# A change to a kernel

A Trainium2 kernel in raw Bass. Each change is traced through the code before it is run; then its result is given, and at the end why.

## The inputs

From the reference program:

~~~python
D_MODEL = 1024
BATCH = 1
SEQ = 256
DEPTH = 2
GRID_W = 64
CTX_LEN = 256
W_CONV = D_MODEL
W_LRU = D_MODEL
W_EVEN = W_CONV + W_LRU
N_LRU_HEADS = 8
LRU_HEAD_DIM = W_LRU // N_LRU_HEADS
CONV_WIDTH = 31
CONV_PAD = (15, 15)
SHORT_CONV_WIDTH = 4
SHORT_CONV_PAD = (2, 1)
LRU_C = 8.0
W_POOL = 2 * D_MODEL
POOL_WINDOWS = (2, 4, 8, 16)
N_POOL_GROUPS = len(POOL_WINDOWS)
POOL_GROUP_DIM = W_POOL // N_POOL_GROUPS
N_EVEN = (DEPTH + 1) // 2
N_ODD = DEPTH // 2
RMS_EPS = 1e-6
LN_EPS = 1e-5
DEPTH_2 = 1
A_HEADS = 4
A_DK = 128
A_DV = 128
A_KW = A_HEADS * A_DK
A_VW = A_HEADS * A_DV
A_CHUNK = 64
B_GROUPS = 4
B_GW = 128
B_W = B_GROUPS * B_GW
B_CHUNK = 2 * GRID_W
D_FF = -(-8 * D_MODEL // (3 * 256)) * 256
N_MOD = 6
EPS = 1e-6
CTX_STATE_COLS = 2 * A_KW + A_VW
IN_COLS = 3 * A_KW + 2 * A_VW + 2 * B_W + 2 * D_MODEL
_drawn_inputs = setup_inputs
def setup_inputs(seed=0):
    out = dict(first_inputs(seed))
    for name, value in second_inputs(seed + 1).items():
        if name != "x":
            out[name + "_2"] = value
    return out
def setup_inputs(seed=0):
    import zlib
    import numpy as np
    out = dict(_drawn_inputs(seed))
    spreads = {}
    factors = {'ev_conv_b': 8.0,
     'ev_ln_g': 5.793,
     'ev_ln_b': 21.59,
     'ev_b_r': 40.606,
     'ev_b_i': 21.451,
     'od_scale': 3.235,
     'ctx_2': 7.93,
     'c_ctx_2': 8.0,
     'b_mod_2': 5.358,
     'g_norm_a_2': 5.222,
     'ln_v_g_2': 8.0,
     'ln_v_b_2': 60.59,
     'b_s_2': 4.482}
    for name, (base, spread) in spreads.items():
        noise = np.random.default_rng([zlib.crc32(name.encode()), seed]).standard_normal(out[name].shape)
        drawn = base * np.exp(spread * noise) if base else spread * noise
        out[name] = __import__('jax').numpy.asarray(drawn.astype(out[name].dtype))
    for name, factor in factors.items():
        out[name] = (out[name] * factor).astype(out[name].dtype)
    return out
~~~

## The kernel

This version passes the check below. Parts that the changes do not touch are left out, as marked.

~~~python
from contextlib import ExitStack
import numpy as np
import concourse.bass as bass
from concourse import mybir
F32 = mybir.dt.float32
F32R = mybir.dt.float32r
I32 = mybir.dt.int32
ALU = mybir.AluOpType
ACT = mybir.ActivationFunctionType
P = 128
D = 1024
T = 256
KT = D // P
RING = 6
BANKS = 4
EPS6, EPS5 = 1e-6, 1e-5
EPS = 1e-6
GRID_W = 64
CONV_TAPS = 31
CONV_LEFT = CONV_TAPS // 2
SCONV_TAPS = 4
SCONV_LEFT = 2
WINDOWS = (2, 4, 8, 16)
HEADS = 4
CHUNK = 64
CHUNKS = T // CHUNK
FF = 2816
FT = FF // P
QUADS = (CONV_TAPS + 1) // 4
# ... lines 30 to 50 left out
ORDER = tiles_in_order()
TILE = {key: n for n, key in enumerate(ORDER)}
NTILES = len(ORDER)
# ... lines 54 to 71 left out
PLACE = psum_groups()
SPLIT_NAMES = ("xb", "va", "vg", "ga", "gb", "ya", "yb", "ou", "og", "oa", "ob", "f", "i", "q", "u", "v", "o", "ga2", "gb2", "pa", "pb", "wo", "ua", "ub",
               "d0", "d1", "d2")
HALVED = [n for n, key in enumerate(ORDER) if key[0] in SPLIT_NAMES]
NTH = {n: i for i, n in enumerate(HALVED)}
HI_RING = 6
MOD_TILES = KT + 3 * KT + 6 * KT
MOD_SLOTS = 4
MOD_ORDER = list(range(MOD_TILES // MOD_SLOTS))
MOD_AT = {g: n for n, g in enumerate(MOD_ORDER)}
PARAMS = [
# ... lines 83 to 87 left out
COL = {}
# ... lines 89 to 92 left out
NCOLS = _n
CONSTS = [("ones", T), ("restart_f", T), ("restart_b", T), ("inv_count", len(WINDOWS) * GRID_W)]
CON = {}
# ... lines 96 to 99 left out
NCONS = _n
class Steps:
    def __init__(self, eng, sem):
        self.eng, self.sem, self.n = eng, sem, 0
    def do(self, ins):
        ins.then_inc(self.sem, 1)
        self.n = self.n + 1
        return self.n
    def sync(self, n=None):
        self.eng.wait_ge(self.sem, self.n if n is None else n)
def build(nc, ins, out):
    with ExitStack() as ctx:
        base = nc.sbuf_base + (-nc.sbuf_base) % 32
        def at(name, kib, shape, dt=F32):
            return nc.alloc_sbuf_tensor_at(name, [P] + shape, dt, offset=base + int(kib * 1024))
        def sem(name):
            return ctx.enter_context(nc.semaphore(name))
        raw = [at(f"raw{j}", 4 * j, [8, P]) for j in range(RING)]
        w_lo = [at(f"w_lo{j}", 4 * j, [8, P], F32R) for j in range(RING)]
        w_hi = [at(f"w_hi{j}", 4 * RING + 4 * j, [8, P], F32R) for j in range(HI_RING)]
        modw = [at(f"modw{j}", 48 + 4 * j, [D]) for j in range(MOD_SLOTS)]
        c_row = at("c_row", 64, [3, D])
        gb2 = at("gb2", 68, [KT, T])
        lnv = at("lnv", 68, [4, T])
        asq = [at("asq0", 64, [2, 2 * T]), at("asq1", 72, [2, 2 * T])]
        x = at("x", 76, [KT, T])
        cols = at("cols", 84, [P + NCOLS])
        con = at("con", 87, [NCONS])
        mod = at("mod", 91, [MOD_TILES])
        mod_c = at("mod_c", 91.375, [2 * KT])
        b1 = at("b1", 91.5, [KT])
        pick = at("pick", 91.5625, [2])
        small = at("small", 91.75, [448])
        ones = at("ones_p", 93.5, [P])[:]
        W = 94
        ident = cols[:, 0:P]
        def col(name, n=0, k=1):
            return cols[:, P + COL[name] + n:P + COL[name] + n + k]
        used = [0]
        def columns(n):
            used[0] += n
            assert used[0] <= 448
            return small[:, used[0] - n:used[0]]
        m0 = [at(f"m0_{k}", kib, [KT, 2 * P]) for k, kib in enumerate((48, 56, W, W + 8, W + 48, W + 56, W + 64, W + 96.25))]
        mrow = [at(f"mrow{j}", W + 109.25 + j, [2 * P]) for j in range(2)]
        cc = at("cc", W + 108.25, [KT, 32])
        ctxT = at("ctxT", W + 72, [KT, T])
        xs = at("xs", W + 80, [KT, T])
        sq0 = at("sq0", W + 88, [KT, T])
        t0 = at("t0", W + 104.25, [2, T])
        h_hi = at("h_hi", W + 16, [2, KT, T], F32R)
        h_lo = at("h_lo", W + 32, [2, KT, T], F32R)
        XW = T + SCONV_TAPS
        rs = at("rs", W + 106.25, [2, T])
        ga = at("ga", W, [KT, T])
        ya_hi = at("ya_hi", W, [KT, T], F32R)
        conv = at("conv", W + 8, [KT, T])
        UW = T + CONV_TAPS + 1
        RW = T + CONV_TAPS - 3
        shifts = [at("shifts0", W + 16, [4, RW]), at("shifts1", W + 32, [4, RW])]
        sg = at("sg", W + 20.5, [3, T])
        upad = at("upad", W + 36.5, [3, UW])
        lnsq = at("lnsq", W + 16, [KT, T])
        lnt = at("lnt", W + 32, [5, T])
        gb = at("gb", W + 16, [KT, T])
        yb_hi = at("yb_hi", W + 24, [KT, T], F32R)
        yb_lo = at("yb_lo", W + 40, [KT, T], F32R)
        ya_lo = at("ya_lo", W + 48, [KT, T], F32R)
        LB = 4
        PAIR_BUF = (0, 2, 0, 2)
        la = at("la", W + 48, [LB, 2, 2 * T])
        lr = at("lr", W + 64, [LB, 2, 2 * T])
        li = at("li", W + 96.25, [LB, 2, 2 * T])
        stmp = at("stmp", W + 72, [4, 2, T])
        xpad = at("xpad", W + 80, [KT, 2, XW])
        sq1 = at("sq1", W + 8, [KT, T])
        t1 = at("t1", W + 56, [KT, T])
        dump = at("dump", W + 8, [D])
        PW = GRID_W + 16
        ROWS = T // GRID_W
        opad = at("opad", W + 16, [16, ROWS, PW])
        og = at("og", W + 36, [16, T])
        d_in = at("d_in", W + 52, [16, T])
        win = [at("win0", W + 68, [16, PW]), at("win1", W + 73, [16, PW])]
        y_hi = at("y_hi", W + 78, [16, T], F32R)
        vr1 = at("vr1", W + 94, [T])
        h1_hi = at("h1_hi", W + 97.25, [KT, T], F32R)
        h1_lo = at("h1_lo", W + 105.25, [KT, T], F32R)
        y_lo = at("y_lo", W + 97.25, [16, T], F32R)
        yt = at("yt", W + 8, [4, 2, T])
        ctx2T = at("ctx2T", W, [KT, T])
        sqc = at("sqc", W + 16, [KT, T])
        sqx = at("sqx", W + 68, [KT, T])
        sq2 = at("sq2", W + 24, [KT, T])
        vr = at("vr", W + 32, [4, T])
        t2 = at("t2", W + 68, [KT, T])
        h2o_hi = at("h2o_hi", W + 36, [KT, T], F32R)
        h2o_lo = at("h2o_lo", W + 44, [KT, T], F32R)
        h2c_hi = at("h2c_hi", W + 52, [KT, T], F32R)
        h2c_lo = at("h2c_lo", W + 60, [KT, T], F32R)
        Lg = at("Lg", W, [2, HEADS, 2, T])
        Kk = at("Kk", W + 16, [2, HEADS, 2, T])
        kdT = at("kdT", W + 32, [HEADS, 2, P])
        u2 = at("u2", W + 52, [HEADS, T])
        v2 = at("v2", W + 56, [HEADS, T])
        St = at("St", W + 60, [CHUNKS, HEADS, P])
        tq = at("tq", W + 68, [HEADS, T])
        qi = at("qi", W + 72, [HEADS, T])
        ki = at("ki", W + 76, [HEADS, T])
        V = at("V", W + 80, [HEADS, 2, T])
        q = at("q", W + 88, [HEADS, T])
        og2 = at("og2", W + 92, [HEADS, T])
        vtok = at("vtok", W + 96.25, [2, 2, HEADS, P])
        wsT = at("wsT", W + 104.25, [HEADS, P])
        bsr = at("bsr", W + 106.25, [HEADS * P])
        sc = at("sc", W + 108.25, [HEADS * 2, P])
        tri = at("tri", W + 112.25, [2, P], I32)
        vn = at("vn", W + 80, [HEADS, T])
        vsq = at("vsq", W + 84, [HEADS, T])
        ga2 = at("ga2", W, [KT, T])
        vt = at("vt", W + 16, [2, HEADS, P])
        ob = at("ob", W + 20, [HEADS, T])
        osq = at("osq", W + 68, [HEADS, T])
        ors = at("ors", W + 72, [HEADS, T])
        o1 = at("o1", W + 76, [HEADS, T])
        oa_hi, oa_lo = at("oa_hi", W + 80, [HEADS, T], F32R), at("oa_lo", W + 84, [HEADS, T], F32R)
        ob_hi, ob_lo = at("ob_hi", W + 24, [HEADS, T], F32R), at("ob_lo", W + 28, [HEADS, T], F32R)
        m_hi, m_lo = at("m_hi", W + 60, [KT, T], F32R), at("m_lo", W + 88, [KT, T], F32R)
        mt = at("mt", W + 96.25, [2, 2, 2, T])
        sq4 = at("sq4", W, [KT, T])
        t4 = at("t4", W + 8, [KT, T])
        h3_hi, h3_lo = at("h3_hi", W + 16, [KT, T], F32R), at("h3_lo", W + 24, [KT, T], F32R)
        ff_hi, ff_lo = at("ff_hi", W + 32, [FT, T], F32R), at("ff_lo", W + 54, [FT, T], F32R)
        v4 = at("v4", W + 76, [2, T])
        sa = at("sa", W + 78, [4, T])
        ff = at("ff", W + 82, [4, T])
        sq5 = at("sq5", W, [KT, T])
        ps = [ctx.enter_context(nc.psum_tensor(f"ps{j}", [P, 2 * T], F32)) for j in range(BANKS)]
        px = [ctx.enter_context(nc.psum_tensor(f"px{j}", [P, 2 * T], F32)) for j in range(4)]
        raw_in = [sem(f"raw_in{j}") for j in range(RING)]
        w_hi_ready, w_lo_ready = sem("w_hi_ready"), sem("w_lo_ready")
        tile_done = sem("tile_done")
        ps_free = [sem(f"ps_free{j}") for j in range(BANKS)]
        mod0_in = [sem(f"mod0_in{n}") for n in range(KT)]
        modw_in = [sem(f"modw_in{j}") for j in range(MOD_SLOTS)]
        modw_used = [sem(f"modw_used{j}") for j in range(MOD_SLOTS)]
        in_cc, in_con, in_x, in_ctx, in_crow = (sem(n) for n in ("in_cc", "in_con", "in_x", "in_ctx", "in_crow"))
        in_crow2 = sem("in_crow2")
        xn_ready = sem("xn_ready")
        modc_ready = sem("modc_ready")
        pre_ready = sem("pre_ready")
        act_hi = sem("act_hi")
        h0_hi = sem("h0_hi")
        y_rounded, y_ready, ff_ready = sem("y_rounded"), sem("y_ready"), sem("ff_ready")
        h0_ready = sem("h0_ready")
        pre0_ready, pick_ready = sem("pre0_ready"), sem("pick_ready")
        xpad_clear, tap_ready = sem("xpad_clear"), sem("tap_ready")
        h_ready = sem("h_ready")
        u_ready = sem("u_ready")
        ga_ready = sem("ga_ready")
        shifts_in = [sem(f"shifts_in{j}") for j in range(2)]
        ya_raw, ya_rounded, ya_ready = sem("ya_raw"), sem("ya_rounded"), sem("ya_ready")
        yb_raw, yb_rounded, yb_ready = sem("yb_raw"), sem("yb_rounded"), sem("yb_ready")
        d_ready, oa_ready, ob_ready, m_ready = sem("d_ready"), sem("oa_ready"), sem("ob_ready"), sem("m_ready")
        cc_ready = sem("cc_ready")
        crow_ready = sem("crow_ready")
        pool_step, added = sem("pool_step"), sem("added")
        sq_ready = sem("sq_ready")
        stat_done = sem("stat_done")
        var_ready = sem("var_ready")
        sd_ready = sem("sd_ready")
        cc_clear, in_con2 = sem("cc_clear"), sem("in_con2")
        mod0_rows = sem("mod0_rows")
        mod0_out = sem("mod0_out")
        mod0_done = sem("mod0_done")
        softplus_in = sem("softplus_in")
        softplus_ex = sem("softplus_ex")
        lru_cols = sem("lru_cols")
        gates_pe = sem("gates_pe")
        gates_out = sem("gates_out")
        exp_ready = sem("exp_ready")
        tanh_ready = sem("tanh_ready")
        prod_ready = sem("prod_ready")
        root_ready = sem("root_ready")
        lru_free = sem("lru_free")
        pads_ready = sem("pads_ready")
        in_ctx2, in_sgu = sem("in_ctx2"), sem("in_sgu")
        lb_in, lb_ex = sem("lb_in"), sem("lb_ex")
        fk = sem("fk")
        logf = sem("logf")
# ... lines 290 to 314 left out
        def psum_of(name, t):
            return ps[PLACE[(name, t)][0]]
        def emptied(eng, name, t):
            bank, before = PLACE[(name, t)]
            eng.wait_ge(ps_free[bank], before + 1)
        def free_of(name, t):
            return ps_free[PLACE[(name, t)][0]]
# ... lines 322 to 327 left out
            def mod0(k):
                sp.dma_start(m0[k][:], ins["mod0_w"][k]).then_inc(mod0_in[k], 16)
            def weights(first, end):
                for n in range(first, end):
                    if n >= RING:
                        sp.wait_ge(tile_done, n - RING + 1)
                    sp.dma_start(raw[n % RING][:], ins["stream"][n]).then_inc(raw_in[n % RING], 16)
# ... lines 335 to 361 left out
        def _(pool):
            def loads(n):
                j, t = n % MOD_SLOTS, MOD_ORDER[n // MOD_SLOTS] * MOD_SLOTS + n % MOD_SLOTS
                if n >= MOD_SLOTS:
                    pool.wait_ge(modw_used[j], n // MOD_SLOTS)
                elif n == 0:
                    pool.wait_ge(mod0_in[KT - 1], 16)
                    pool.wait_ge(mod0_rows, 2)
                pool.dma_start(modw[j][:], ins["mod_w"][t]).then_inc(modw_in[j], 16)
            def shifted_copies(t):
                emptied(pool, "va", t)
                if t >= 2:
                    pool.wait_ge(tile_done, TILE[("cv", t - 2)] + 1)
                for g in range(4):
                    for d in range(4):
                        pool.dma_start(shifts[t % 2][32 * d:32 * d + 32, g, :],
                                       upad[32 * g:32 * g + 32, t % 3, d:d + RW]).then_inc(shifts_in[t % 2], 16)
            M = Steps(pool, pool_step)
            def add_up(bufs, signal, ready, n, step=1):
                before = [0] * len(bufs)
                for k in range(1, n):
                    for e, (dst, src) in enumerate(bufs):
                        pool.wait_ge(signal, ready + (step * k + e + 1 if step else 1))
                        if k > 1:
                            M.sync(before[e])
                        a = pool.tensor_tensor(dst, src[:, 0, :] if k == 1 else dst, src[:, k, :], ALU.add)
                        if k == n - 1:
                            a.then_inc(added, 1)
                        else:
                            before[e] = M.do(a)
            copies_after = {3: (0,), 5: (1,), 7: (2, 3), 11: (4, 5), 15: (6,), 17: (7,)}
            for g in range(MOD_TILES // MOD_SLOTS):
                if g == 17:
                    pool.wait_ge(sg_act, 1)
                    add_up([(vn[:, 0, :], v2), (vsq[:, 0, :], vsq)], sg_act, 0, HEADS, 0)
                elif g == 19:
                    add_up([(sq4[:, 0, :], sq4)], sq_ready, 6 * KT, KT - 1)
# ... lines 399 to 410 left out
        def _(pe):
            def first_rows(k):
                pe.wait_ge(mod0_in[k], 16)
                if k >= 2:
                    pe.wait_ge(mod0_out, k - 1)
                for e in range(2):
                    for n in range(4):
                        last = pe.matmul(px[k % 2][32 * n:32 * n + 32, 0:2 * P], cc[:, 4 * e + n, :], m0[k][:, 4 * e + n, :],
                                         start=(e == 0), stop=(e == 1))
                last.then_inc(mod0_rows, 1)
            def first_columns(k):
                pe.wait_ge(mod0_out, k + 1)
                if k < 2:
                    pe.wait_ge(var_ready, 2)
                    pe.wait_ge(pick_ready, 1)
                else:
                    pe.wait_ge(modc_ready, k - 1)
                for e in range(2):
                    last = pe.matmul(px[2 + k % 2][:, 2 * e:2 * e + 2], mrow[k % 2][:, e * P:(e + 1) * P], pick[:], start=True,
                                     stop=True)
                last.then_inc(mod0_done, 1)
            def stats(bank, squares, ready, signal=sq_ready, tiles=KT, step=1):
                for k in range(tiles):
                    pe.wait_ge(signal, ready + step * k + 1)
                    last = pe.matmul(bank[:, 0:T], ones, squares(k), start=(k == 0),
                                     stop=(k == tiles - 1))
                last.then_inc(stat_done, 1)
            def two_chunks(bank, squares, n, ready):
                pe.wait_ge(added, n)
                pe.matmul(bank[:, 0:T], ones, squares[:, 0, :], start=True, stop=False)
                pe.wait_ge(sq_ready, ready)
                pe.matmul(bank[:, 0:T], ones, squares[:, KT - 1, :], start=False, stop=True).then_inc(stat_done, 1)
            def weights(name, t):
                n = TILE[(name, t)]
                pe.wait_ge(raw_in[n % RING], 16 * (n // RING + 1))
                return raw[n % RING]
            def bank_of(name, t):
                bank, before = PLACE[(name, t)]
                if before:
                    pe.wait_ge(ps_free[bank], before)
                return ps[bank]
            def half(name, t, moving, width=T, ready=None, tiles=KT, first=True, last=True):
                w = weights(name, t)
                o = bank_of(name, t) if first else psum_of(name, t)
                for k in range(tiles):
                    if ready is not None:
                        pe.wait_ge(ready[0], ready[1] + k + 1)
                    mm = pe.matmul(o[:, 0:width], w[:, k, :], moving(k), start=(first and k == 0),
                                   stop=(last and k == tiles - 1))
                mm.then_inc(tile_done, 1)
            def split_weights(name, t):
                n = TILE[(name, t)]
                pe.wait_ge(w_lo_ready, NTH[n] + 1)
                return w_hi[NTH[n] % HI_RING], w_lo[n % RING]
            def three(o, wh, wl, hi, lo, start, stop):
                pe.matmul(o, wh, hi, start=start, stop=False)
                pe.matmul(o, wh, lo, start=False, stop=False)
                return pe.matmul(o, wl, hi, start=False, stop=stop)
            def thirds(name, t, hi, lo, width=T, ready=None, tiles=KT, first=True, last=True):
                wh, wl = split_weights(name, t)
                o = bank_of(name, t) if first else psum_of(name, t)
                for k in range(tiles):
                    if ready is not None:
                        pe.wait_ge(ready[0], ready[1] + k + 1)
                    mm = three(o[:, 0:width], wh[:, k, :], wl[:, k, :], hi(k), lo(k), first and k == 0,
                               last and k == tiles - 1)
                mm.then_inc(tile_done, 1)
            def side_by_side(tiles, hi, lo, ready, take=True, last=True):
                for k in range(KT):
                    pe.wait_ge(ready[0], ready[1] + k + 1)
                    for name, t in tiles:
                        wh, wl = split_weights(name, t)
                        o = bank_of(name, t) if k == 0 and take else psum_of(name, t)
                        mm = three(o[:, 0:T], wh[:, k, :], wl[:, k, :], hi(k), lo(k), k == 0, last and k == KT - 1)
                        if k == KT - 1:
                            mm.then_inc(tile_done, 1)
            pe.wait_ge(cc_clear, 2)
            stats(px[2], lambda k: sq0[:, k, :], 0)
# ... lines 489 to 491 left out
            def xb(t, k):
                wh, wl = split_weights("xb", t)
                o = bank_of("xb", t) if k == 0 else psum_of("xb", t)
                mm = three(o[:, :], wh[:, k, :], wl[:, k, :], h_hi[:, :, k, :], h_lo[:, :, k, :], k == 0, k == KT - 1)
                if k == KT - 1:
                    mm.then_inc(tile_done, 1)
            def wave(k):
                pe.wait_ge(h0_ready, 2 * k + 2)
                for t in range(min(k, 4)):
                    xb(t, k)
                if k < 4:
                    for c in range(k + 1):
                        xb(k, c)
# ... lines 505 to 518 left out
            def gates(head):
                pair, e = head // 2, head % 2
                w = weights("gate", pair)
                pe.wait_ge(u_ready, head + 1)
                for b in range(4):
                    if head:
                        pe.wait_ge(gates_out, 4 * (head - 1) + b + 1)
                    mm = pe.matmul(px[b][:, :], w[:, 4 * e + b, :], xpad[:, head, :, SCONV_LEFT:SCONV_LEFT + T],
                                   start=True, stop=True)
                    mm.then_inc(tile_done if e == 1 and b == 3 else gates_pe, 1)
            def convolve(t):
                w, o = weights("cv", t), bank_of("cv", t)
                pe.wait_ge(shifts_in[t % 2], 256 * (t // 2 + 1))
                for n in range(QUADS):
                    for g in range(4):
                        c = slice(32 * g, 32 * g + 32)
                        mm = pe.matmul(o[c, 0:T], w[:, n, c], shifts[t % 2][:, g, 4 * n:4 * n + T], start=(n == 0),
                                       stop=(n == QUADS - 1))
                mm.then_inc(tile_done, 1)
            def va_vg(t):
                thirds("va", t, *own)
                thirds("vg", t, *own)
            va_vg(0)
            gates(0)
            va_vg(1)
            gates(1)
            va_vg(2)
            convolve(0)
            va_vg(3)
            convolve(1)
            gates(2)
            va_vg(4)
            gates(3)
            convolve(2)
            va_vg(5)
            convolve(3)
            gates(4)
            va_vg(6)
            gates(5)
            convolve(4)
            va_vg(7)
            gates(6)
            convolve(5)
            thirds("ga", 0, *own)
            gates(7)
            thirds("ga", 1, *own)
            convolve(6)
            thirds("ga", 2, *own)
            thirds("ga", 3, *own)
            convolve(7)
            for t in range(4, KT):
                thirds("ga", t, *own)
            pe.wait_ge(gates_out, 32)
            stats(px[0], lambda k: conv[:, k, :], 0, ln_sq)
            stats(px[1], lambda k: lnsq[:, k, :], 0, ln_sq)
            for t in range(KT):
                thirds("gb", t, *own)
            ya = (lambda k: ya_hi[:, k, :], lambda k: ya_lo[:, k, :])
            yb = (lambda k: yb_hi[:, k, :], lambda k: yb_lo[:, k, :])
            for t in range(4):
                thirds("ya", t, *ya, last=False, ready=(ya_ready, 0) if t == 0 else None)
            for t in range(4):
                thirds("yb", t, *yb, first=False, ready=(yb_ready, 0) if t == 0 else None)
            for t in range(4, KT):
                thirds("ya", t, *ya, last=False)
            for t in range(4, KT):
                thirds("yb", t, *yb, first=False)
            two_chunks(px[0], sq1, 1, 3 * KT)
            h1 = (lambda k: h1_hi[:, k, :], lambda k: h1_lo[:, k, :])
            side_by_side([("ou", t) for t in range(4)], *h1, (h_ready, 0))
            for t in range(4, 2 * KT):
                thirds("ou", t, *h1)
            for t in range(2 * KT):
                thirds("og", t, *h1)
            two_chunks(px[1], sqx, 2, 4 * KT)
            for t in range(KT):
                w, o = weights("grp", t), bank_of("grp", t)
                pe.wait_ge(d_ready, t // 2 + 1)
                for e in range(2):
                    for k in range(4):
                        mm = pe.matmul(o[:, e * T:(e + 1) * T], w[:, 4 * e + k, :], d_in[:, 4 * (t // 2) + k, :],
                                       start=(k == 0), stop=(k == 3))
                mm.then_inc(tile_done, 1)
            for t0_ in range(0, KT, 4):
                for t in range(t0_, t0_ + 4):
                    thirds("oa", t, lambda k: y_hi[:, k, :], lambda k: y_lo[:, k, :], last=False,
                           ready=(y_ready, 0) if t == 0 else None)
                for t in range(t0_, t0_ + 4):
                    thirds("ob", t, lambda k: y_hi[:, KT + k, :], lambda k: y_lo[:, KT + k, :], first=False,
                           ready=(y_ready, KT) if t == 0 else None)
            both = ((h2o_hi, h2o_lo), (h2c_hi, h2c_lo))
            for t in range(4):
                wh, wl = split_weights("f", t)
                o = bank_of("f", t)
                for k in range(KT):
                    if t == 0:
                        pe.wait_ge(h_ready, KT + k + 1)
                    three(o[:, T:2 * T], wh[:, k, :], wl[:, k, :], h2c_hi[:, k, :], h2c_lo[:, k, :], k == 0, k == KT - 1)
                if t == 0:
                    two_chunks(px[0], sq2, 4, 6 * KT)
                    two_chunks(px[2], sqc, 4, 6 * KT)
            side_by_side([("f", t) for t in range(4)], lambda k: h2o_hi[:, k, :], lambda k: h2o_lo[:, k, :],
                         (h_ready, 2 * KT), take=False)
            def both_tokens(name, t):
                wh, wl = split_weights(name, t)
                o = bank_of(name, t)
                for s in range(2):
                    hi, lo = both[s]
                    for k in range(KT):
                        mm = three(o[:, s * T:(s + 1) * T], wh[:, k, :], wl[:, k, :], hi[:, k, :], lo[:, k, :], k == 0,
                                   k == KT - 1)
                mm.then_inc(tile_done, 1)
            for t in range(4, 2 * HEADS):
                both_tokens("f", t)
            for t in range(HEADS):
                both_tokens("i", t)
            own2 = (lambda k: h2o_hi[:, k, :], lambda k: h2o_lo[:, k, :])
            thirds("q", 0, *own2)
            for s in range(2):
                for n in range(2):
                    for hd in range(HEADS):
                        if s == 0 and n == 0:
                            emptied(pe, "i", hd)
                        last = pe.transpose(px[2 * s + n][:, hd * P:(hd + 1) * P], V[:, hd, s, n * P:(n + 1) * P], ident)
                    last.then_inc(hg_pe, 1)
            for t in range(1, HEADS):
                thirds("q", t, *own2)
            def keys(d, s):
                for n in range(2):
                    pe.wait_ge(hg_act, 4 + 4 * d)
                    for hd in range(2):
                        for tile in range(2):
                            last = pe.transpose(px[n][:, (2 * hd + tile) * P:(2 * hd + tile + 1) * P],
                                                Kk[:, d, 2 * n + hd, s, tile * P:(tile + 1) * P], ident)
                    last.then_inc(hg_pe, 1)
            def context_state(d):
                pe.wait_ge(hg_act, 4 + 4 * d + 2)
                for hd in range(HEADS):
                    for tile in range(2):
                        last = pe.matmul(px[0][:, hd * P:(hd + 1) * P], kdT[:, hd, tile, :], vtok[:, 1, tile, hd, :],
                                         start=(tile == 0), stop=(tile == 1))
                last.then_inc(hg_pe, 1)
            def chunk_state(d, n):
                if n == 0:
                    pe.wait_ge(hg_act, 4 + 4 * d + 4)
                if n == 1:
                    pe.wait_ge(hg_dve, 9 * d + 6)
                c = (0, 1, 2)[n] if d == 0 else (3, 2, 1)[n]
                rows = slice((c % 2) * CHUNK, (c % 2 + 1) * CHUNK)
                for hd in range(HEADS):
                    last = pe.matmul(px[n % 2][:, hd * P:(hd + 1) * P], kdT[rows, hd, c // 2, :],
                                     vtok[rows, 0, c // 2, hd, :], start=True, stop=True)
                last.then_inc(hg_pe, 1)
            def scores(d):
                pe.wait_ge(hg_dve, 9 * d + 8)
                for hd in range(HEADS):
                    for tile in range(2):
                        t = slice(tile * P, (tile + 1) * P)
                        r = 2 * (hd % 2) + tile
                        last = pe.matmul(px[hd // 2][:, r * P:(r + 1) * P], ki[:, hd, t], qi[:, hd, t], start=True,
                                         stop=True)
                last.then_inc(hg_pe, 1)
            def outputs(d):
                pe.wait_ge(hg_dve, 9 * d + 9)
                for hd in range(HEADS):
                    for tile in range(2):
                        o = px[2 + hd // 2][:, (hd % 2) * T + tile * P:(hd % 2) * T + (tile + 1) * P]
                        pe.matmul(o, vtok[:, 0, tile, hd, :], sc[:, 2 * hd + tile, :],
                                  start=(d == 0 and hd % 2 == 0 and tile == 0), stop=False, skip_group_check=True)
                    for c in range(CHUNKS):
                        t = slice(c * CHUNK, (c + 1) * CHUNK)
                        o = px[2 + hd // 2][:, (hd % 2) * T + c * CHUNK:(hd % 2) * T + (c + 1) * CHUNK]
                        last = pe.matmul(o, St[:, c, hd, :], tq[:, hd, t], start=False, stop=True,
                                         skip_group_check=True)
                last.then_inc(hg_pe, 1)
            thirds("u", 0, *own2)
            thirds("u", 1, *own2)
            pe.wait_ge(hg_dve, 1)
            keys(0, 1)
            thirds("u", 2, *own2)
            context_state(0)
            thirds("u", 3, *own2)
            pe.wait_ge(hg_dve, 5)
            keys(0, 0)
            thirds("v", 0, *own2)
            chunk_state(0, 0)
            thirds("v", 1, *own2)
            chunk_state(0, 1)
            chunk_state(0, 2)
            thirds("v", 2, *own2)
            scores(0)
            thirds("v", 3, *own2)
            thirds("o", 0, *own2)
            outputs(0)
            thirds("o", 1, *own2)
            for n, src in ((0, vn), (1, vsq)):
# ... lines 715 to 757 left out
            for t in range(HEADS):
                for name, hi, lo, ready in (("pa", oa_hi, oa_lo, oa_ready), ("pb", ob_hi, ob_lo, ob_ready)):
                    wh, wl = split_weights(name, t)
                    o = bank_of(name, t)
                    pe.wait_ge(ready, 1)
                    for e in range(2):
                        for k in range(4):
                            mm = three(o[:, e * T:(e + 1) * T], wh[:, 4 * e + k, :], wl[:, 4 * e + k, :], hi[:, k, :],
                                       lo[:, k, :], k == 0, k == 3)
                    mm.then_inc(tile_done, 1)
            wh, wl = split_weights("wo", 0)
            o = bank_of("wo", 0)
            for k in range(KT):
                pe.wait_ge(m_ready, k // 2 + 1)
                mm = three(o[:, 0:T], wh[:, k, :], wl[:, k, :], m_hi[:, k, :], m_lo[:, k, :], k == 0, k == KT - 1)
            mm.then_inc(tile_done, 1)
            for t in range(1, KT):
                thirds("wo", t, lambda k: m_hi[:, k, :], lambda k: m_lo[:, k, :])
# ... lines 776 to 788 left out
        def _(act):
            S = Steps(act, act_step)
            split = [0]
            def highs(name, t):
                while split[0] < len(HALVED) and HALVED[split[0]] <= TILE[(name, t)]:
                    n = HALVED[split[0]]
                    act.wait_ge(raw_in[n % RING], 16 * (n // RING + 1))
                    if split[0] >= HI_RING:
                        act.wait_ge(tile_done, HALVED[split[0] - HI_RING] + 1)
                    act.activation(w_hi[split[0] % HI_RING][:], raw[n % RING][:], ACT.Copy).then_inc(w_hi_ready, 1)
                    split[0] += 1
            def done(name, t):
                highs(*ORDER[min(TILE[(name, t)] + RING - 2, NTILES - 1)])
                act.wait_ge(tile_done, TILE[(name, t)] + 1)
# ... lines 803 to 815 left out
            def rows_out(k):
                act.wait_ge(mod0_rows, k + 1)
                if k >= 2:
                    act.wait_ge(mod0_done, k - 1)
                act.activation(mrow[k % 2][:], px[k % 2][:, 0:2 * P], ACT.Copy).then_inc(mod0_out, 1)
            def first_high(k):
                for n, (src, w) in enumerate(((ctxT, 1), (xs, 0))):
                    act.wait_ge(pre0_ready, 2 * k + n + 1)
                    act.activation(h_hi[:, n, k, :], src[:, k, :], ACT.Identity, bias=modS[:, k, w:w + 1]).then_inc(h0_hi, 1)
# ... lines 825 to 840 left out
            def shifted(count, dst, src, shift):
                for k in range(KT):
                    act.wait_ge(pre_ready, count + k + 1)
                    act.activation(dst[:, k, :], src[:, k, :], ACT.Identity, bias=shift[:, k:k + 1]).then_inc(act_hi, 1)
# ... lines 845 to 856 left out
            def vg_out(t):
                done("vg", t)
                if t >= 3:
                    emptied(act, "va", t - 3)
                act.activation(sg[:, t % 3, :], psum_of("vg", t)[:, 0:T], ACT.Sigmoid).then_inc(free_of("vg", t), 1)
            def conv_out(t):
                done("cv", t)
                act.activation(conv[:, t, :], psum_of("cv", t)[:, 0:T], ACT.Identity,
                               bias=col("ev_conv_b", t)).then_inc(free_of("cv", t), 1)
            def silu_out(name, t, dst):
                done(name, t)
                act.activation(dst[:, t, :], psum_of(name, t)[:, 0:T], ACT.Silu).then_inc(free_of(name, t), 1)
            def ga_out(t):
                done("ga", t)
                act.activation(ga[:, t, :], psum_of("ga", t)[:, 0:T], ACT.Copy).then_inc(free_of("ga", t), 1)
            def sigmoids(head):
                p = head // 2
                if p >= 2:
                    act.wait_ge(lru_free, 2 * p - 2)
                for g in range(4):
                    if head % 2 and g == 3:
                        act.wait_ge(tile_done, TILE[("gate", p)] + 1)
                    else:
                        act.wait_ge(gates_pe, 7 * p + 4 * (head % 2) + g + 1)
                    d, dst, bias = g // 2, (li if g % 2 else lr), ("ev_b_i" if g % 2 else "ev_b_r")
                    act.activation(dst[:, PAIR_BUF[p] + head % 2, d, :], px[g][:, :], ACT.Sigmoid,
                                   bias=col(bias, KT * d + head)).then_inc(gates_out, 1)
# ... lines 884 to 900 left out
            def roots(p):
                for head in (2 * p, 2 * p + 1):
                    act.wait_ge(prod_ready, head + 1)
                    r = lr[:, PAIR_BUF[p] + head % 2]
                    act.activation(r, r, ACT.Sqrt).then_inc(root_ready, 1)
# ... lines 906 to 955 left out
            def sqrt_of(n, t):
                act.activation(warm, warm, ACT.Sqrt).then_inc(act_step, 1)
                S.n += 1
                act.wait_ge(var_ready, n)
                S.sync()
                act.activation(t, t, ACT.Sqrt).then_inc(sd_ready, 1)
            sqrt_of(3, lnt[:, 3, :])
            highs("gb", 5)
            def conv_silu(part):
                act.wait_ge(ln_norm, part + 1)
                for k in range(4 * part, 4 * part + 4):
                    act.activation(conv[:, k, :], conv[:, k, :], ACT.Silu, scale=col("ev_ln_g", k),
                                   bias=col("ev_ln_b", k)).then_inc(ln_silu, 1)
            def ya_high(part):
                act.wait_ge(ya_raw, part + 1)
                c = slice(4 * part, 4 * part + 4)
                act.activation(ya_hi[:, c, :], conv[:, c, :], ACT.Copy).then_inc(ya_rounded, 1)
            def yb_high(n, first, end):
                act.wait_ge(yb_raw, n)
                act.activation(yb_hi[:, first:end, :], gb[:, first:end, :], ACT.Copy).then_inc(yb_rounded, 1)
# ... lines 976 to 986 left out
            def squares(name, t, dst):
                emptied(act, name, t)
                act.activation(dst[:, t, :], x[:, t, :], ACT.Square).then_inc(sq_ready, 1)
# ... lines 990 to 1017 left out
            highs("ob", 1)
            shifted(KT, h2c_hi, t2, sh2[1])
            for t in range(KT):
                done("ob", t)
# ... lines 1022 to 1026 left out
            act.activation(vr[:, 2, :], vr[:, 2, :], ACT.Sqrt).then_inc(sd_ready, 1)
            shifted(2 * KT, h2o_hi, t2, sh2[0])
            act.wait_ge(lb_in, 1)
            act.activation(lb_t[0], lb_t[0], ACT.Exp).then_inc(lb_ex, 1)
            act.activation(lb_t[1], lb_t[1], ACT.Exp).then_inc(lb_ex, 1)
            def log_of(d):
                act.wait_ge(fk, d + 1)
                act.activation(Lg[:, d], Lg[:, d], ACT.Ln).then_inc(logf, 1)
            def i_out(t):
                done("i", t)
                act.activation(V[:, t, :, :], psum_of("i", t)[:].rearrange("p (s t) -> p s t", s=2), ACT.Copy) \
                   .then_inc(free_of("i", t), 1)
# ... lines 1039 to 1060 left out
            def keys_out(d, s):
                for n in range(2):
                    act.wait_ge(hg_pe, 4 + 10 * d + 3 * s + n + 1)
                    act.activation(kdT[:, 2 * n:2 * n + 2, :, :],
                                   px[n][:].rearrange("p (h t d) -> p h t d", h=2, t=2), ACT.Copy) \
                       .then_inc(hg_act, 1)
            def out_of(name, t, dst, func):
                done(name, t)
                act.activation(dst[:, t, :], psum_of(name, t)[:, 0:T], func).then_inc(free_of(name, t), 1)
# ... lines 1070 to 1077 left out
            for t in range(2):
                out_of("u", t, u2, ACT.Gelu_apprx_tanh)
            keys_out(0, 0)
            out_of("u", 2, u2, ACT.Gelu_apprx_tanh)
            out_of("u", 3, u2, ACT.Gelu_apprx_tanh)
            act.wait_ge(hg_pe, 4 + 3)
            keys_out(0, 1)
            for t in range(HEADS):
                out_of("v", t, v2, ACT.Gelu_apprx_tanh)
            act.wait_ge(hg_act, 4)
            for t in range(HEADS):
                emptied(act, "v", t)
            act.activation(vsq[:], v2[:], ACT.Square).then_inc(sg_act, 1)
            out_of("o", 0, og2, ACT.Silu)
            out_of("o", 1, og2, ACT.Silu)
# ... lines 1093 to 1140 left out
        def _(v):
            S = Steps(v, dve_step)
            split = [0]
            def lows(name, t):
                while split[0] < len(HALVED) and HALVED[split[0]] <= TILE[(name, t)]:
                    n = HALVED[split[0]]
                    v.wait_ge(w_hi_ready, split[0] + 1)
                    v.tensor_tensor(w_lo[n % RING][:], raw[n % RING][:], w_hi[split[0] % HI_RING][:].bitcast(F32),
                                    ALU.subtract).then_inc(w_lo_ready, 1)
                    split[0] += 1
            def ahead(name, t, by=4):
                lows(*ORDER[min(TILE[(name, t)] + by, NTILES - 1)])
            def done(name, t):
                ahead(name, t)
                v.wait_ge(tile_done, TILE[(name, t)] + 1)
            def tt_(o, a, b, op):
                return v.tensor_tensor(o, a, b, op)
            def modulate(count, src, rstd, scale, shift, tmp, hi, lo):
                for s in range(KT + 2):
                    if s < KT:
                        v.scalar_tensor_tensor(out=tmp[:, s, :], in0=src[:, s, :], scalar=scale[:, s:s + 1], in1=rstd,
                                               op0=ALU.mult, op1=ALU.mult).then_inc(pre_ready, 1)
                    if s >= 2:
                        k = s - 2
                        v.wait_ge(act_hi, count + k + 1)
                        v.scalar_tensor_tensor(out=lo[:, k, :], in0=tmp[:, k, :], scalar=shift[:, k:k + 1],
                                               in1=hi[:, k, :].bitcast(F32), op0=ALU.add,
                                               op1=ALU.subtract).then_inc(h_ready, 1)
            def mod_tiles(g, row, first=0, n=MOD_SLOTS):
                for s in range(first, first + n):
                    t = g * MOD_SLOTS + s
                    v.wait_ge(modw_in[s], 16 * (MOD_AT[g] + 1))
                    v.scalar_tensor_tensor(out=modw[s][:], in0=modw[s][:], scalar=1.0, in1=c_row[:, row, :],
                                           op0=ALU.mult, op1=ALU.mult,
                                           accum_out=mod[:, t:t + 1]).then_inc(modw_used[s], 1)
# ... lines 1176 to 1194 left out
            def softplus_start():
                v.wait_ge(softplus_ex, 1)
                S.do(v.tensor_scalar(lam_t[2], lam_t[0], 2.0, None, ALU.add))
                S.sync()
                S.do(v.reciprocal(lam_t[2], lam_t[2]))
                S.sync()
                S.do(tt_(lam_t[0], lam_t[0], lam_t[2], ALU.mult))
                S.sync()
                S.do(tt_(lam_t[2], lam_t[0], lam_t[0], ALU.mult))
                S.sync()
                S.do(v.tensor_scalar(lam_t[3], lam_t[2], 1 / 17, 1 / 15, ALU.mult, ALU.add))
# ... lines 1206 to 1252 left out
                def tap(n):
                    return xpad[:, t, :, n:n + T], col("ev_sconv_w", KT * n + t)
# ... lines 1255 to 1267 left out
            def gated(t):
                v.wait_ge(tile_done, TILE[("va", t)] + 1)
                emptied(v, "vg", t)
                if t >= 3:
                    v.wait_ge(shifts_in[(t - 3) % 2], 256 * ((t - 3) // 2 + 1))
                v.tensor_tensor(upad[:, t % 3, CONV_LEFT:CONV_LEFT + T], psum_of("va", t)[:, 0:T], sg[:, t % 3, :], ALU.mult) \
                 .then_inc(free_of("va", t), 1)
            def mods_used(g):
                for s in range(MOD_SLOTS):
                    v.wait_ge(modw_used[s], g)
            def affine_cols(scale, shift, g, b_name, b0, q0, src=mod):
                S.do(tt_(shift, src[:, q0:q0 + KT], col(b_name, b0, KT), ALU.add))
                S.do(tt_(scale, src[:, q0 + KT:q0 + 2 * KT], col(b_name, b0 + KT, KT), ALU.add))
                S.sync()
                S.do(v.scalar_tensor_tensor(out=scale, in0=scale, scalar=1.0, in1=g, op0=ALU.add, op1=ALU.mult))
# ... lines 1283 to 1370 left out
            def four(part):
                return slice(4 * part, 4 * part + 4)
            def to_four(a):
                return a.rearrange("p (n t) -> p n t", n=1).to_broadcast([P, 4, T])
            def normalised(part):
                c = conv[:, four(part), :]
                S.do(tt_(c, c, to_four(lnt[:, 0, :]), ALU.subtract))
                S.sync()
                v.tensor_tensor(c, c, to_four(lnt[:, 4, :]), ALU.mult).then_inc(ln_norm, 1)
            def ya_product(part):
                v.wait_ge(ln_silu, 4 * part + 4)
                v.wait_ge(ga_ready, part + 1)
                c = conv[:, four(part), :]
                v.tensor_tensor(c, c, ga[:, four(part), :], ALU.mult).then_inc(ya_raw, 1)
            def ya_low(part):
                v.wait_ge(ya_rounded, part + 1)
                v.tensor_tensor(ya_lo[:, four(part), :], conv[:, four(part), :], ya_hi[:, four(part), :].bitcast(F32),
                                ALU.subtract).then_inc(ya_ready, 4)
            def yb_product(first, end):
                for k in range(first, end):
                    emptied(v, "gb", k)
                v.tensor_tensor(gb[:, first:end, :], gb[:, first:end, :],
                                xpad[:, first:end, 1, SCONV_LEFT:SCONV_LEFT + T], ALU.mult).then_inc(yb_raw, 1)
            def yb_low(n, first, end):
                v.wait_ge(yb_rounded, n)
                v.tensor_tensor(yb_lo[:, first:end, :], gb[:, first:end, :], yb_hi[:, first:end, :].bitcast(F32),
                                ALU.subtract).then_inc(yb_ready, end - first)
# ... lines 1398 to 1418 left out
            def add_to_x(name, t, gate):
                done(name, t)
                xt = x[:, t, :]
                v.scalar_tensor_tensor(out=xt, in0=psum_of(name, t)[:, 0:T], scalar=gate[:, t:t + 1],
                                       in1=xt, op0=ALU.mult, op1=ALU.add).then_inc(free_of(name, t), 1)
# ... lines 1424 to 1427 left out
            def rstd(stat, bank, width, eps, t, dst, var_n):
                v.wait_ge(stat_done, stat)
                v.tensor_scalar(t, bank, 1.0 / width, eps, ALU.mult, ALU.add).then_inc(var_ready, 1)
                v.wait_ge(sd_ready, var_n)
                S.do(v.reciprocal(dst, t))
                S.sync()
# ... lines 1434 to 1439 left out
            def window(g):
# ... lines 1441 to 1445 left out
                for n, size in enumerate(steps):
                    rest = sum(k // 4 for k in steps[n + 1:])
                    lo, hi_ = 8 - rest, 8 + GRID_W + rest
                    back, ahead = (1, 0) if size == 2 else (size // 4, size // 4)
                    S.do(tt_(win[n % 2][:, :, lo:hi_], src[:, :, lo - back:hi_ - back], src[:, :, lo + ahead:hi_ + ahead],
                             ALU.add))
                    S.sync()
                    src = win[n % 2]
                return src[:, :, 8:8 + GRID_W]
            def inner(g):
                return opad[:, 4 * g:4 * g + 4, :, 8:8 + GRID_W].rearrange("p a r c -> p (a r) c")
            def second_mods(g, s, row, dst, t, last):
                v.wait_ge(modw_in[s], 16 * (MOD_AT[g] + 1))
                S.sync()
                out_ = modw[s][:] if last else dump[:]
                a = v.scalar_tensor_tensor(out=out_, in0=modw[s][:], scalar=1.0, in1=c_row[:, row, :], op0=ALU.mult,
                                           op1=ALU.mult, accum_out=dst[:, t:t + 1])
                if last:
                    a.then_inc(modw_used[s], 1)
                else:
                    S.do(a)
# ... lines 1467 to 1515 left out
            S.do(tt_(gate1, mod[:, 3 * KT:4 * KT], col("mod_b", 5 * KT, KT), ALU.add))
            modulate(KT, ctx2T, vr[:, 3, :], sc2[1], sh2[1], t2, h2c_hi, h2c_lo)
            S.sync()
            for t in range(KT):
# ... lines 1520 to 1531 left out
            S.sync()
            modulate(2 * KT, x, vr[:, 3, :], sc2[0], sh2[0], t2, h2o_hi, h2o_lo)
            def first_block_out():
                S.do(v.reciprocal(vr[:, 0, :], vr[:, 1, :]))
                S.sync()
                for k in range(KT):
                    v.scalar_tensor_tensor(out=x[:, k, :], in0=x[:, k, :], scalar=col("final_g", k), in1=vr[:, 0, :],
                                           op0=ALU.mult, op1=ALU.mult).then_inc(x3_ready, 1)
# ... lines 1540 to 1577 left out
            def scans(d):
                v.wait_ge(logf, d + 1)
                along = slice(None) if d == 0 else slice(None, None, -1)
                starts = con[:, CON["restart_b" if d else "restart_f"]:][:, 0:T]
                all_on = con[:, CON["ones"]:CON["ones"] + T]
                for hd in range(HEADS):
                    for s, keep in ((0, starts), (1, all_on)):
                        S.do(v.tensor_tensor_scan(Lg[:, d, hd, s, along], keep[:, along], Lg[:, d, hd, s, along], 0.0,
                                                  ALU.mult, ALU.add))
                S.sync()
            def chunks(a):
                return a.rearrange("p h (c t) -> p h c t", t=CHUNK)
            def wide(c):
                return c.rearrange("p (h n a) -> p h n a", h=HEADS, a=1).to_broadcast([P, HEADS, CHUNKS, CHUNK])
# ... lines 1592 to 1652 left out
            def centre_v():
                lows("o", 3)
                v.wait_ge(sg_pe, 1)
                S.do(v.tensor_scalar(lnv[:, 0, :], px[0][:, 0:T], 1.0 / (HEADS * P), None, ALU.mult))
                S.sync()
                S.do(tt_(lnv[:, 1, :], lnv[:, 0, :], lnv[:, 0, :], ALU.mult))
                v.wait_ge(sg_pe, 2)
                S.do(v.tensor_scalar(lnv[:, 2, :], px[1][:, 0:T], 1.0 / (HEADS * P), EPS, ALU.mult, ALU.add))
                S.sync()
                v.tensor_tensor(lnv[:, 3, :], lnv[:, 2, :], lnv[:, 1, :], ALU.subtract).then_inc(var_ready, 1)
            def normalise_v():
# ... lines 1664 to 1667 left out
                def by_token(a):
                    return a.rearrange("p (n t) -> p n t", n=1).to_broadcast([P, HEADS, T])
                lows("ga2", 3)
                S.do(tt_(vn[:], v2[:], by_token(lnv[:, 0, :]), ALU.subtract))
                S.sync()
                S.do(tt_(vn[:], vn[:], by_token(lnv[:, 1, :]), ALU.mult))
# ... lines 1674 to 1694 left out
            S.sync()
            def split_of(hi, lo, src):
                S.do(v.tensor_copy(hi[:], src[:]))
                S.sync()
                return tt_(lo[:], src[:], hi[:].bitcast(F32), ALU.subtract)
            lows("gb2", 2)
            v.wait_ge(sg_pe, 5)
# ... lines 1702 to 1731 left out
            S.sync()
            v.tensor_tensor(ob[:], ob[:], u2[:], ALU.mult).then_inc(sg_dve, 1)
            lows("gb2", 7)
            v.wait_ge(sg_dve, 2)
# ... lines 1736 to 1783 left out
def halves(w, tiles, k0=0, n=8):
    w = w[k0 * P:(k0 + n) * P]
    b = w.reshape(n, P, w.shape[1] // P, P)[:, :, list(tiles), :].transpose(2, 1, 0, 3)
    if n < 8:
        b = np.concatenate([b, np.zeros((b.shape[0], P, 8 - n, P), b.dtype)], axis=2)
    return b
def pairs(w):
    return w.reshape(4, P, w.shape[1] // (2 * P), 2, P).transpose(2, 1, 3, 0, 4).reshape(-1, P, 8, P)
# ... lines 1792 to 1822 left out
def kernel(**inputs):
# ... lines 1824 to 1826 left out
    def feature_major(v):
        return np.ascontiguousarray(v.reshape(T, KT, P).transpose(2, 1, 0))
# ... lines 1829 to 1835 left out
    rows = [np.ones((P, T)), np.tile(tt % CHUNK != 0, (P, 1)), np.tile(tt % CHUNK != CHUNK - 1, (P, 1)),
            np.tile(1.0 / np.concatenate(count), (P, 1))]
# ... lines 1838 to 1855 left out
    ins = {n: nc.dram_tensor(f"in_{n}", v.shape, mybir.dt.from_np(v.dtype), kind="ExternalInput").ap()
           for n, v in arrays.items()}
    out = nc.dram_tensor("out_xT", (P, KT, T), F32, kind="ExternalOutput").ap()
# ... lines 1859 to 1863 left out
~~~

## The check

Each version is built for the chip and then run in the instruction-level simulator with its race detector on. The run must end, and the outputs must be finite and agree with the reference within bounds. A version can fail by a data race, a semaphore race, a deadlock, NaN or inf, wrong values, a read of memory that it has not written, or a refusal by the build. The simulator fills memory that was never written with NaN and refuses most reads of bytes that still belong to an earlier tile.

## Change 1, to the kernel above

~~~diff
--- before.py
+++ after.py
@@ -194,14 +194,16 @@
         vr = at("vr", W + 32, [4, T])
         t2 = at("t2", W + 68, [KT, T])
         h2o_hi = at("h2o_hi", W + 36, [KT, T], F32R)
-        h2o_lo = at("h2o_lo", W + 44, [KT, T], F32R)
-        h2c_hi = at("h2c_hi", W + 52, [KT, T], F32R)
+        h2o_lo = at("h2o_lo", W + 52, [KT, T], F32R)
+        h2c_hi = at("h2c_hi", W + 44, [KT, T], F32R)
+        h2_hi = at("h2_hi", W + 36, [2, KT, T], F32R)
+        h2_lo = at("h2_lo", W + 52, [2, KT, T], F32R)
         h2c_lo = at("h2c_lo", W + 60, [KT, T], F32R)
         Lg = at("Lg", W, [2, HEADS, 2, T])
         Kk = at("Kk", W + 16, [2, HEADS, 2, T])
         kdT = at("kdT", W + 32, [HEADS, 2, P])
-        u2 = at("u2", W + 52, [HEADS, T])
-        v2 = at("v2", W + 56, [HEADS, T])
+        u2 = at("u2", W + 44, [HEADS, T])
+        v2 = at("v2", W + 48, [HEADS, T])
         St = at("St", W + 60, [CHUNKS, HEADS, P])
         tq = at("tq", W + 68, [HEADS, T])
         qi = at("qi", W + 72, [HEADS, T])
@@ -606,7 +608,6 @@
                 for t in range(t0_, t0_ + 4):
                     thirds("ob", t, lambda k: y_hi[:, KT + k, :], lambda k: y_lo[:, KT + k, :], first=False,
                            ready=(y_ready, KT) if t == 0 else None)
-            both = ((h2o_hi, h2o_lo), (h2c_hi, h2c_lo))
             for t in range(4):
                 wh, wl = split_weights("f", t)
                 o = bank_of("f", t)
@@ -622,11 +623,8 @@
             def both_tokens(name, t):
                 wh, wl = split_weights(name, t)
                 o = bank_of(name, t)
-                for s in range(2):
-                    hi, lo = both[s]
-                    for k in range(KT):
-                        mm = three(o[:, s * T:(s + 1) * T], wh[:, k, :], wl[:, k, :], hi[:, k, :], lo[:, k, :], k == 0,
-                                   k == KT - 1)
+                for k in range(KT):
+                    mm = three(o[:, :], wh[:, k, :], wl[:, k, :], h2_hi[:, :, k, :], h2_lo[:, :, k, :], k == 0, k == KT - 1)
                 mm.then_inc(tile_done, 1)
             for t in range(4, 2 * HEADS):
                 both_tokens("f", t)
~~~

### Trace

1. The diff, hunk by hunk.
 - Allocation: `h2o_lo` goes from W+44 to W+52 and `h2c_hi` from W+52 to W+44. New views are `h2_hi` at W+36 and `h2_lo` at W+52, both `[2, KT, T]` F32R. `u2` moves from W+52 to W+44 and `v2` from W+56 to W+48.
 - PE: the tuple `both` is removed.
 - PE: `both_tokens` (f4..f7, i0..i3) replaces its loop over `s` with one 2T-wide `three` per k. No wait and no semaphore count is altered.

2. Do the new views name the right bytes? One `[KT, T]` F32R buffer is 8*256*4 = 8192 bytes, or 8 KiB. The map is `h2o_hi` 36-44, `h2c_hi` 44-52, `h2o_lo` 52-60, `h2c_lo` 60-68. `h2_hi` spans 36-52, so index 0 is `h2o_hi` and index 1 is `h2c_hi`. `h2_lo` spans 52-68, so index 0 is `h2o_lo` and index 1 is `h2c_lo`. For k=3, `h2_hi[:, 1, 3, :]` starts at 36+8+3 = 47 KiB, and `h2c_hi[:, 3, :]` starts at 44+3 = 47 KiB. The views match at k=0 and k=7 too.

3. Does the joined matmul put own and context tokens in the old columns? The old code wrote `o[:, s * T:(s + 1) * T]`, with s=0 own and s=1 context. `o[:, :]` is `[P, 512]`, and the moving operand `[P, 2, 256]` runs own first and then context. Columns 0..255 are own and 256..511 context, which is what `i_out` unpacks with `"p (s t) -> p s t"`. The f0..f3 code uses the same halves: context in `o[:, T:2 * T]`, own in 0:T.

4. Is the instruction legal? 512 fp32 outputs are 2048 bytes, exactly one bank, and the moving limit in the Trainium skill's TensorE page is 128x512 for all dtypes. The outer free step is 8*256 = 2048 elements, within a 16-bit step. Dim 0 is still the partition, so both blocks stay within a partition's row. Weights and both operands are F32R, as `xb` already has them at this width.

5. Accumulation flags: each tile has 8*3 = 24 matmuls. `start` is true only on the first (k=0, `wh*hi`), and `stop` only on the third of k=7. The start write covers all 512 columns, so bits are cleared and set for the whole bank, and the remaining 23 add. The old form had two starts in one bank; the new form has one. The bank is taken once through `bank_of`, which waits for `ps_free`. `tile_done` still rises by one per tile.

6. Are both halves written before f4 reads them? f0 waits `h_ready` at `KT + k + 1`, up to 16, for the context. `side_by_side(..., (h_ready, 2 * KT), take=False)` waits 17..24 for own. Each `h_ready` increment is on the DVE write of `lo`, which first waits `act_hi` at `count + k + 1` for ACT's `hi`. At `h_ready` 24 all 16 hi chunks and all 16 lo chunks exist. `both_tokens` is later in PE's program, so the joined read needs no further wait. The aliases `h2_hi` and `h2_lo` are never written under their own names, and step 2 gives them written bytes.

7. `h2c_hi` is now written earlier over 44-52. What lived there? `og` is `[16, T]` at W+36, covering 36-52, so its chunks 8..15 sit there. Previously the `h2o` pair replaced `og`, in the later `modulate(2 * KT, ...)`. The new writer is ACT's `shifted(KT, h2c_hi, t2, sh2[1])`, which waits `pre_ready` 9..16. Those come from DVE's `modulate(KT, ctx2T, ...)`. Could `og` still be needed? The lines forming y from `grp` and `og` are left out. The oa matmuls need `y_ready`. In the printed DVE program the y work must precede ob, and the `modulate(KT, ...)` call comes after the left-out block, right after the `gate1` line and before the loop over t.

8. Is the order in step 7 enforced for ACT's write? ACT also calls `highs("ob", 1)` first. If the order is grp7, oa0..oa3, ob0, ob1, as the PE loops issue them, the raw slot of ob1 could be refilled only after `tile_done` for grp7, so the `grp` reads of `d_in` are over. The y reads of `og` on DVE come before the `pre_ready` increments in that queue. The skill's VectorE page describes the engine starting a next op only after the pipe empties, and the PSUM page calls its queue strict FIFO. An increment on a later DVE instruction therefore follows those reads. ACT's own reads for rounding y would be of `yt` at 8-16, outside 44-52. The exact y lines are not printed, so a small doubt stays.

9. `h2o_lo` now lies at 52-60, over `d_in` (52-68) chunks 0..7. DVE writes it in `modulate(2 * KT, ...)`, after the loop over ob. PE's `d_in` reads are in grp tiles, and ob tiles follow them on PE. Closed by the ob completions that lead to the norm through `squares` and `two_chunks(px[0], sq2, 4, ...)`: its rstd is an input of this modulate.

10. While f0..f3 read context, does making the own half damage them? ACT writes `h2o_hi` at 36-44 and DVE writes `h2o_lo` at 52-60. The context reads are 44-52 and 60-68. `t2` is at 68-76, `vr` at 32-36, `sq2` at 24-32. These ranges are disjoint.

11. `u2` takes 44-48 and `v2` 48-52, 4 KiB each, both over `h2c_hi`. Its last readers are the i tiles. The first `u2` write is `out_of("u", 0, ...)`, whose `done` waits `tile_done` of u0, which PE issues after i3. Matmuls complete in program order, so the context reads are over. `v2` is written later still. Leaving `u2` at 52 would have struck live `h2o_lo`; the move puts it in the dead half.

12. Does anything else use 44-52 while `u2` and `v2` live? `kdT` is 32-36, `h2o_hi` 36-44, `St` 60-68, `tq` 68-72, `ga2` 0-8, `vt` 16-20, `ob` 20-24, its split 24-32, `m_hi` 60-68. `ff_hi` is 32-54, but it belongs to the feed-forward after wo, while `u2` ends at `ob[:], ob[:], u2[:]` before pb. None meets 44-52 in that life.

13. Does the moved `h2o_lo` (52-60) survive q, u, v, o, ga2 and gb2? Former tenants `u2` and `v2` are gone from there. `St` starts at 60, and so does `m_hi`. `ff_lo` (54-76) comes after wo. Nothing lands in 52-60 during that life.

14. Pool reads `v2` in `add_up` by name, after `sg_act` 1, raised by the Square that follows the four `v2` writes behind `emptied(act, "v", t)`. The handle moves with the buffer. The removed `both` has no other printed use.

15. Weighing: the layout, column order, accumulation flags and lifetimes agree. The riskiest new access is ACT's `h2c_hi` write over `og`'s upper half. It is held by `act.wait_ge(pre_ready, count + k + 1)` with count = KT, behind DVE's y work in program order. The forecast is that the version passes, with the remaining doubt in the left-out y lines.

Verdict before the run: it passes the check (chance of passing: 90 in 100).

### Result

The version read memory that it had not written, or went out of bounds.

~~~text
RuntimeError: Attempt to read data for sbuf tensor h2_hi_144 (id: 101) accessed memory that's potentially conflicting with
  - h2o_hi_141 (line 114, 
~~~

## Trying a fix

The message, cut after `(line 114,`, refuses a read through `h2_hi_144` (id 101) because its bytes conflict with `h2o_hi_141`. Both names are allocated at W+36. ACT writes that half with `shifted(2 * KT, h2o_hi, t2, sh2[0])`, so the bytes belong to `h2o_hi`. The change made `both_tokens` read `h2_hi[:, :, k, :]`, a separate allocation that nothing writes. Step 6 noted the missing writes and took equal addresses as enough. `h2_lo` has the same slip over `h2o_lo` and `h2c_lo`, as has the second half of `h2_hi` over `h2c_hi`. A repair that keeps the joined read must make producers and readers use one tensor per pair. Slices of the two wide tensors at the allocation do this for every user, while `both_tokens` keeps its joined read.

~~~diff
--- before.py
+++ after.py
@@ -194,10 +194,8 @@
         vr = at("vr", W + 32, [4, T])
         t2 = at("t2", W + 68, [KT, T])
-        h2o_hi = at("h2o_hi", W + 36, [KT, T], F32R)
-        h2o_lo = at("h2o_lo", W + 52, [KT, T], F32R)
-        h2c_hi = at("h2c_hi", W + 44, [KT, T], F32R)
         h2_hi = at("h2_hi", W + 36, [2, KT, T], F32R)
         h2_lo = at("h2_lo", W + 52, [2, KT, T], F32R)
-        h2c_lo = at("h2c_lo", W + 60, [KT, T], F32R)
+        h2o_hi, h2c_hi = h2_hi[:, 0, :, :], h2_hi[:, 1, :, :]
+        h2o_lo, h2c_lo = h2_lo[:, 0, :, :], h2_lo[:, 1, :, :]
         Lg = at("Lg", W, [2, HEADS, 2, T])
         Kk = at("Kk", W + 16, [2, HEADS, 2, T])
~~~

Every printed write of the four halves now goes through `h2_hi` or `h2_lo`, the tensors that `both_tokens` reads, at unchanged addresses. Waits and counts stay as they were. The new risk is that the four names are now access patterns: printed uses index them as `[:, k, :]`, which such a pattern accepts, but a left-out use might need a handle. Reuse of one half by `u2` and `v2` could also expose an ordering fault. Both risks look small. Chance of passing: 88 in 100.

The patched version passed the check.

The pass confirms that one tensor name for writer and reader satisfies the check, and that the sliced names serve all uses, left-out ones included; the patched version was not run on a chip. The wide read stays. Addresses, instructions and waits are those of the failing version, so the patch quiets a check on names and gives up nothing.

## Why change 1 failed

The deciding rule comes from the check, which "refuses most reads of bytes that still belong to an earlier tile": bytes belong to the tensor that last wrote them, though another tensor is placed at the same address. Before the change, `both` gave the reader the same four names that the writers used. A chip addresses bytes, not names, and the `h_ready` waits up to 24 precede the read, so only the checker objects.

The trace in hindsight. Step 6 went wrong. It saw that the aliases "are never written under their own names" and closed the point by the address arithmetic of step 2. The printed code pointed the other way: `xb` reads `h_hi[:, :, k, :]`, and `first_high` writes `h_hi[:, n, k, :]`, one name for both sides. Where the kernel overlays tensors, such as `ga` and `ya_hi`, the new name is written before it is read.

Step 8 is also loose. It says that the Vector engine starts a next op only after the pipe empties, while the Trainium skill's VectorE page adds that a next instruction that is not held starts earlier. The page's stale-data warning concerns reading what an earlier instruction wrote, whereas step 8 asks whether earlier reads are over, and nothing printed shows its conclusion to be false. The patched version keeps that order and passed.

Step 15 names the `h2c_hi` write over `og` as the riskiest new access, when the access that failed was the read through `h2_hi`. Steps 2 to 5 hold when recounted: 8 KiB per buffer, 24 matmuls per tile, 512 columns.

To carry over. When a change adds a second allocation over live buffers in order to read them, check that the writes go through that same allocation; in this simulator equal addresses do not pass ownership from one tensor name to another.
